# A change to a kernel

A Trainium2 kernel in raw Bass for eight cores. Each change is traced through the code before it is run; then its result is given, and at the end why.

## The inputs

From the reference program:

~~~python
D_MODEL = 1024
BATCH = 8
SEQ = 2048
DEPTH = 4
GRID_W = 64
HEAD_DIM = 64
N_Q_HEADS = 8
N_KV_HEADS = 2
Q_GROUP = N_Q_HEADS // N_KV_HEADS
ATTN_DIM = N_Q_HEADS * HEAD_DIM
KV_DIM = N_KV_HEADS * HEAD_DIM
Q_BLOCK = 128
ROPE_THETA = 10000.0
ROPE_AXIS_DIM = HEAD_DIM // 2
CONV_HEADS = 8
CONV_DIM = CONV_HEADS * HEAD_DIM
IN_DIM = ATTN_DIM + 2 * KV_DIM + 3 * CONV_DIM
MIX_DIM = ATTN_DIM + CONV_DIM
POOL_WINDOWS = (2, 4, 8, 16)
POOL_GROUP = D_MODEL // len(POOL_WINDOWS)
D_FF = 2816
N_EVEN = (DEPTH + 1) // 2
N_ODD = DEPTH // 2
RMS_EPS = 1e-6
kernel_name = "hybrid_attn_shortconv_pool_convffn_encoder"
def setup_inputs(seed: int = 0) -> dict:
    key = jax.random.key(seed)
    ks = jax.random.split(key, 12)
    f32 = jnp.float32
    x = jax.random.normal(ks[0], (BATCH, SEQ, D_MODEL), f32)
    norm_g = 1.0 + 0.05 * jax.random.normal(ks[1], (DEPTH, 4, D_MODEL), f32)
    mix_w_in = jax.random.normal(ks[2], (N_EVEN, D_MODEL, IN_DIM), f32) * D_MODEL ** -0.5
    q_norm_g = 1.0 + 0.05 * jax.random.normal(ks[3], (N_EVEN, HEAD_DIM), f32)
    k_norm_g = 1.0 + 0.05 * jax.random.normal(ks[4], (N_EVEN, HEAD_DIM), f32)
    sconv_w = jax.random.normal(ks[5], (N_EVEN, 3, CONV_DIM), f32) * 3 ** -0.5
    mix_w_out = jax.random.normal(ks[6], (N_EVEN, MIX_DIM, D_MODEL), f32) * MIX_DIM ** -0.5
    pool_w = jax.random.normal(ks[7], (N_ODD, len(POOL_WINDOWS), POOL_GROUP, POOL_GROUP), f32) * POOL_GROUP ** -0.5
    pool_scale = 1.0 + 0.1 * jax.random.normal(ks[8], (N_ODD, D_MODEL), f32)
    ffn_w_up = jax.random.normal(ks[9], (DEPTH, D_MODEL, 2 * D_FF), f32) * D_MODEL ** -0.5
    ffn_conv_w = jax.random.normal(ks[10], (DEPTH, 3, 2 * D_FF), f32) * 3 ** -0.5
    ffn_w_down = jax.random.normal(ks[11], (DEPTH, D_FF, D_MODEL), f32) * D_FF ** -0.5
    return {"x": x, "norm_g": norm_g, "mix_w_in": mix_w_in, "q_norm_g": q_norm_g,
            "k_norm_g": k_norm_g, "sconv_w": sconv_w, "mix_w_out": mix_w_out,
            "pool_w": pool_w, "pool_scale": pool_scale, "ffn_w_up": ffn_w_up,
            "ffn_conv_w": ffn_conv_w, "ffn_w_down": ffn_w_down}
~~~

## The kernel

This version passes the check below. Parts that the changes do not touch are left out, as marked.

~~~python
import itertools
from contextlib import ExitStack
import numpy as np
import concourse.bass as bass
import concourse.mybir as mybir
from concourse.bass_utils import run_bass_kernel_spmd
F32 = mybir.dt.float32
BF16 = mybir.dt.bfloat16
AF = mybir.ActivationFunctionType
ALU = mybir.AluOpType
S = 2048
D = 1024
NCH = 8
DFF = 2816
NFC = 22
DEPTH = 4
# ... lines 17 to 19 left out
SB_END = 229344
GR = 32
PERM64 = np.array([(d + 16) if (d % 32) < 16 else (d - 16) for d in range(64)])
POOL_W = (2, 4, 8, 16)
# ... lines 24 to 27 left out
        self.off = {}
    def add(self, name, ncols):
        self.off[name] = self.n
# ... lines 31 to 47 left out
    for gi in range(4):
# ... lines 49 to 52 left out
PL = make_prm_layout()
def fm(vec, nchunk):
    return np.ascontiguousarray(vec.reshape(nchunk, 128).T)
def pack_prm(norm_g, q_norm_g, k_norm_g, sconv_w, pool_scale, ffn_conv_w):
    prm = np.zeros((128, PL.n), np.float32)
# ... lines 58 to 77 left out
    for o_ in range(2):
        o = PL.off[f"psc{o_}"]
        prm[:, o:o + 8] = fm(pool_scale[o_], 8)
    for gi in range(4):
# ... lines 82 to 113 left out
    for base in (768 + 512, 768 + 1024, 768):
# ... lines 115 to 122 left out
def pack_w_out(w):
    return np.ascontiguousarray(w.reshape(8, 128, 8, 128).transpose(2, 1, 0, 3).reshape(8, 128, 1024))
def pack_w_up(w):
    u = w[:, :DFF].reshape(8, 128, NFC, 128)
    g = w[:, DFF:].reshape(8, 128, NFC, 128)
# ... lines 128 to 134 stand in the diff
    __slots__ = ("ap", "space", "lo", "hi", "p0", "p1")
    def __init__(self, ap, space, lo, hi, p0, p1):
        self.ap, self.space, self.lo, self.hi, self.p0, self.p1 = ap, space, lo, hi, p0, p1
class Buf:
    def __init__(self, t, space, off, ncols, es):
        self.t, self.space, self.off, self.ncols, self.es = t, space, off, ncols, es
    def __call__(self, c0, c1, p0=0, p1=128):
# ... lines 142 to 179 left out
class Prog:
# ... lines 181 to 183 left out
        self.sb_top = SB_BASE
# ... lines 185 to 188 left out
        self.at = {"sb": [[set() for _ in range(nsb)] for _ in range(2)],
                   "ps": [[set() for _ in range(nps)] for _ in range(2)]}
# ... lines 191 to 194 left out
        self.bias = 0
    def alloc(self, ncols, dtype, name=None):
        es = 4 if dtype == F32 else 2
        nbytes = (ncols * es + 31) // 32 * 32
        off = self.sb_top
        self.sb_top += nbytes
        assert self.sb_top <= SB_END, f"SBUF overflow {self.sb_top}"
        self.nbuf += 1
        t = self.nc.alloc_sbuf_tensor_at(f"{name or 'b'}_{self.nbuf}", [128, ncols], dtype, offset=off)
        return Buf(t, "sb", off, ncols, es)
    def alloc_at(self, off, ncols, dtype, name=None):
        es = 4 if dtype == F32 else 2
        self.nbuf += 1
        t = self.nc.alloc_sbuf_tensor_at(f"{name or 'b'}_{self.nbuf}", [128, ncols], dtype, offset=off)
        return Buf(t, "sb", off, ncols, es)
# ... lines 210 to 223 left out
    def add(self, eng, fn, reads=(), writes=(), dma=None, cost=100.0, table=None):
# ... lines 225 to 232 left out
        op.eng = eng
# ... lines 234 to 365 left out
    def emit(self):
        nc = self.nc
        with ExitStack() as st:
# ... lines 369 to 377 left out
            for eng in by_eng:
                seen = {}
                for op in by_eng[eng]:
                    last = {}
                    for p in op.deps:
                        po = self.ops[p]
                        key = ("d", po.dsem) if po.is_dma else ("e", po.eng)
                        at = po.dval if po.is_dma else place[p]
# ... lines 386 to 400 left out
            def run(engname, e):
                for op, last in plan[engname]:
                    need = []
                    for key, (_, p) in last:
                        sem = dsem[key[1]] if key[0] == "d" else esem[key[1]]
                        need.append((sem, self.ops[p].sigval))
# ... lines 407 to 419 left out
            with nc.Block() as block:
                @block.tensor
                def _(e):
                    run("pe", e)
                @block.scalar
                def _(e):
                    run("act", e)
                @block.vector
                def _(e):
                    run("dve", e)
                @block.gpsimd
                def _(e):
                    run("pool", e)
                @block.sync
                def _(e):
# ... lines 435 to 439 left out
    return n
def act_ns(out, ptrs):
    return 110.0 + 90.0 * ptrs + 0.833 * width(out)
def dve_ns(out, psum):
# ... lines 444 to 449 stand in the diff
    def __call__(self, c0, c1, p0=0, p1=128):
        assert 0 <= c0 < c1 <= self.ncols
        return self.parent(self.base + c0, self.base + c1, p0, p1)
class DummyBuf:
    def __call__(self, c0, c1, p0=0, p1=128):
        return View(None, "sb", 0, 0, p0, p1)
class Builder:
    def __init__(self, layers, plan=None):
        self.layers = layers
# ... lines 459 to 462 left out
        P = Prog(nc)
        P.record = plan is None
        self.P = P
        dt = nc.dram_tensor
        self.d_x = dt("xT", [NCH, 128, S], F32, kind="ExternalInput").ap()
        self.d_prm = dt("prm", [128, PL.n], F32, kind="ExternalInput").ap()
        self.d_cos = dt("cosT", [128, S], F32, kind="ExternalInput").ap()
        self.d_sin = dt("sinT", [128, S], F32, kind="ExternalInput").ap()
        self.d_win = dt("w_in", [2, NIN, 128, 1024], F32, kind="ExternalInput").ap()
# ... lines 472 to 478 stand in the diff
        self.xT = P.alloc(NCH * S, F32, "xT")
        self.HW = S + 2
        self.hT = P.alloc(NCH * self.HW, BF16, "hT")
        self.prm = P.alloc(PL.n, F32, "prm")
# ... lines 483 to 506 stand in the diff
    def xt(self, c, t0, t1):
        return self.xT(c * S + t0, c * S + t1)
    def ht(self, c, t0, t1):
        return self.hT(c * self.HW + t0 + 1, c * self.HW + t1 + 1)
# ... lines 511 to 513 left out
    def mm(self, out, lhsT, rhs, start, stop, cost=None):
        self.P.add("pe", lambda e: e.matmul(out.ap, lhsT.ap, rhs.ap, start=start, stop=stop),
                   reads=[lhsT, rhs], writes=[out],
                   cost=max(60.0, 2.5 + width(out) / 2.4) if cost is None else cost)
    def act(self, out, in_, func, bias=None, scale=1.0):
        reads = [in_]
        kw = {}
        if bias is not None:
            reads.append(bias)
            kw["bias"] = bias.ap
        if isinstance(scale, View):
            reads.append(scale)
            kw["scale"] = scale.ap
        else:
            kw["scale"] = float(scale)
        op = self.P.add("act", lambda e: e.activation(out=out.ap, in_=in_.ap, func=func, **kw),
                   reads=reads, writes=[out], cost=act_ns(out, len(reads) - 1), table=TABLE.get(func))
        op.rank = op.idx + self.P.bias + self.act_bias
# ... lines 532 to 535 left out
    def tt(self, eng, out, in0, in1, op):
        self.P.add(eng, lambda e: e.tensor_tensor(out=out.ap, in0=in0.ap, in1=in1.ap, op=op),
                   reads=[in0, in1], writes=[out], cost=self.ew_ns(eng, out, (in0, in1)))
    def stt(self, eng, out, in0, scalar, in1, op0, op1):
        reads = [in0, in1]
        if isinstance(scalar, View):
            reads.append(scalar)
            sc = scalar.ap
        else:
            sc = float(scalar)
        self.P.add(eng, lambda e: e.scalar_tensor_tensor(out=out.ap, in0=in0.ap, scalar=sc, in1=in1.ap, op0=op0, op1=op1),
                   reads=reads, writes=[out], cost=self.ew_ns(eng, out, (in0, in1)) + 40.0)
    def ts(self, eng, out, in0, s1, op0, s2=None, op1=None):
        reads = [in0]
        a1 = s1
        if isinstance(s1, View):
            reads.append(s1)
            a1 = s1.ap
        a2 = s2
        if isinstance(s2, View):
            reads.append(s2)
            a2 = s2.ap
        if op1 is None:
            self.P.add(eng, lambda e: e.tensor_scalar(out=out.ap, in0=in0.ap, scalar1=a1, scalar2=None, op0=op0),
                       reads=reads, writes=[out], cost=self.ew_ns(eng, out, (in0,)))
        else:
            self.P.add(eng, lambda e: e.tensor_scalar(out=out.ap, in0=in0.ap, scalar1=a1, scalar2=a2, op0=op0, op1=op1),
                       reads=reads, writes=[out], cost=self.ew_ns(eng, out, (in0,)))
    def recip(self, out, in_):
        self.P.add("dve", lambda e: e.reciprocal(out=out.ap, in_=in_.ap), reads=[in_], writes=[out], cost=100.0 + 6.37 * width(out))
    def memset(self, eng, out, val):
        self.P.add(eng, lambda e: e.memset(out.ap, val), writes=[out])
    def copy(self, eng, out, in_):
        self.P.add(eng, lambda e: e.tensor_copy(out=out.ap, in_=in_.ap), reads=[in_], writes=[out],
                   cost=self.ew_ns(eng, out, (in_,)))
# ... lines 571 to 573 left out
                   cost=dve_ns(out, False) + 60.0)
    def dma_in(self, queue, out, src_ap, key):
        self.P.add(queue, lambda e: e.dma_start(out=out.ap, in_=src_ap), writes=[out], dma=key,
# ... lines 577 to 592 stand in the diff
    def w_get(self, src_fn, ncols):
        if self.plan is None:
            self.w_reqs.append((src_fn, ncols))
            return self.dummy
        i = self.w_next_get
        self.w_next_get += 1
        assert self.plan[i][1] == ncols
# ... lines 600 to 610 stand in the diff
        while self.w_next_issue < len(self.plan) and self.w_next_issue < self.w_next_get + self.W_AHEAD:
            j = self.w_next_issue
            src_fn, ncols = self.plan[j]
            size = ncols * 2
            lo = self.w_head
            if lo + size > self.WRING_BYTES:
                lo = 0
            hi = lo + size
# ... lines 619 to 623 left out
            buf = self.w_bufcache[key]
            semk = f"w{j % self.W_NSEM}"
            op = self.P.add("pool", (lambda sf, b, n: (lambda e: e.dma_start(out=b(0, n).ap, in_=sf())))(src_fn, buf, ncols),
                            writes=[buf(0, ncols)], dma=semk, cost=ncols * 128 * 2 / 130.0)
            prev = self.w_semlast.get(semk)
# ... lines 629 to 631 left out
            self.w_items[j] = (lo, hi, buf, op)
            self.w_head = hi
            self.w_next_issue += 1
# ... lines 635 to 642 stand in the diff
        self.memset("dve", self.ones(0, 128), 1.0)
        self.memset("dve", self.blk(0, 128), 0.0)
# ... lines 645 to 873 stand in the diff
        def nb():
            turn[0] += 1
            return turn[1][turn[0] % len(turn[1])]
# ... lines 877 to 880 left out
        def win_get(k):
            return self.w_get((lambda e_=e, k_=k: self.d_win[e_, k_]), 1024)
        def proj(bank, wsl, t0, n=512):
# ... lines 884 to 888 left out
        self.P.add("dve", lambda en: en.reduce_max(out=self.cst(2, 3).ap, in_=self.prm(oq, oq + 64).ap,
                                                   axis=mybir.AxisListType.X, apply_absolute_value=True),
                   reads=[self.prm(oq, oq + 64)], writes=[self.cst(2, 3)])
        self.P.add("dve", lambda en: en.reduce_max(out=self.cst(3, 4).ap, in_=self.prm(ok, ok + 64).ap,
                                                   axis=mybir.AxisListType.X, apply_absolute_value=True),
# ... lines 894 to 901 stand in the diff
            self.dma_in("sp", ct(0, 512), self.d_cos[:, t0:t0 + 512], "cos0")
            self.dma_in("sp", stb(0, 512), self.d_sin[:, t0:t0 + 512], "sin0")
        def rope(wsl, tt, gname, j):
# ... lines 905 to 918 stand in the diff
            self.tt("pool", t1(0, 512), t1(0, 512), t2(0, 512), ALU.add)
            if j is not None:
                self.tt("dve", qT(j * S + t0, j * S + t0 + 512), t1(0, 512), r(0, 512), ALU.mult)
# ... lines 922 to 926 left out
        def values(wv, tk):
            b = nb()
            for kc in range(NCH):
                self.mm(self.bank(b, 0, 128), self.ht(kc, tk * 128, tk * 128 + 128),
                        wv(kc * 128, kc * 128 + 128), kc == 0, kc == NCH - 1)
# ... lines 932 to 943 stand in the diff
            wgb = win_get(13 + c)
            for tt in range(4):
# ... lines 946 to 952 stand in the diff
            for tt in range(4):
# ... lines 954 to 965 stand in the diff
            for d in range(NCH):
                wsl = self.w_get((lambda e_=e, d_=d: self.d_wout[e_, d_]), 1024)
                b = ybanks[d % len(ybanks)]
# ... lines 969 to 976 stand in the diff
                    self.copy("dve", evv, self.bank(b))
                    self.tt("pool", sq(0, 512), evv, evv, ALU.mult)
                else:
                    self.act(sq(0, 512), self.bank(b), AF.Square)
                    self.act(evv, self.bank(b), AF.Copy, scale=gv)
                if pend is not None:
                    self.mm(self.bank(sbank), self.ones(0, 128), pend(0, 512), d == 1, False)
                    yield
# ... lines 985 to 991 stand in the diff
                if shadow:
                    self.stt("dve", evv, evv, self.pc(f"g{li}_1", d), r(0, 512), ALU.mult, ALU.mult)
                    self.tt("dve", xv, xv, evv, ALU.add)
                else:
# ... lines 996 to 1002 stand in the diff
                else:
# ... lines 1004 to 1029 stand in the diff
            yield from queries(2)
            have[0] = 2
            yield from conv(2)
# ... lines 1033 to 1035 left out
        def outs():
            while landed[0] < 1:
                yield
            yield from outproj(0, (6,), 7, True, evs[0])
        landed = [0]
        fill = itertools.chain(rest(), outs())
# ... lines 1042 to 1053 stand in the diff
            g = j // 2
            sb0 = (i % 2) * 2
            for hh in range(2):
                p0, p1 = hh * 64, hh * 64 + 64
# ... lines 1058 to 1060 left out
            pt = ptbig[i % 3]
# ... lines 1062 to 1064 left out
        def pv_step(i):
            j, qt, kc = steps[i]
            g = j // 2
            pt = ptbig[i % 3]
# ... lines 1069 to 1079 left out
        for i in range(len(steps) + 1):
            if i < len(steps):
                j, qt, kc = steps[i]
# ... lines 1083 to 1092 left out
            if i >= 1:
                P.bias = -4000
                pv_step(i - 1)
# ... lines 1096 to 1104 stand in the diff
def get_builder(layers):
    key = tuple(layers)
    if key not in _CACHE:
# ... lines 1108 to 1144 left out
~~~

## The check

Each version is built for the chip and then run in the instruction-level simulator with its race detector on. The run must end, and the outputs must be finite and agree with the reference within bounds. A version can fail by a data race, a semaphore race, a deadlock, NaN or inf, wrong values, a read of memory that it has not written, or a refusal by the build. The simulator fills memory that was never written with NaN and refuses most reads of bytes that still belong to an earlier tile. The race detector takes semaphore waits and drains, with what follows from them, as order. Queue order serves between TensorE's matmuls and transposes, except in the row-tile case below; on another engine it does not order a compute instruction's write after an earlier compute instruction's read, whatever the distance. It also counts as data races, when nothing orders them, two engines on one PSUM bank and 32-partition quadrant, reads included; two matmuls from different row tiles of one tiling mode into one bank and quadrant; and two Pool instructions in which different Q7 cores both read or both write the same 16 partitions, the cores being counted from each operand's start partition. A wait on an engine's compute instruction covers its earlier compute instructions. Most reads of SBUF or PSUM bytes last written under another tensor's name are refused, padding included.

## Change 1, to the kernel above

~~~diff
--- before.py
+++ after.py
@@ -128,7 +128,7 @@
     ug = np.stack([u, g], axis=3)
     return np.ascontiguousarray(ug.transpose(2, 1, 0, 3, 4).reshape(NFC, 128, 2048))
 def pack_w_dn(w):
-    return np.ascontiguousarray(w.reshape(NFC, 128, 1024))
+    return np.ascontiguousarray(w.reshape(2, 11, 128, 8, 128).transpose(3, 0, 2, 1, 4).reshape(16, 128, 1408))
 def pack_w_pool(w):
     return np.ascontiguousarray(w.reshape(4, 2, 128, 256).transpose(0, 2, 1, 3).reshape(4, 128, 512))
 class View:
@@ -444,6 +444,7 @@
     return (200.0 if psum else 160.0) + 1.042 * width(out)
 def pool_ns(out):
     return 120.0 + 2.33 * width(out)
+WMAX = 688
 class Sub:
     def __init__(self, parent, base, ncols):
         self.parent, self.base, self.ncols = parent, base, ncols
@@ -472,7 +473,7 @@
         self.d_wout = dt("w_out", [2, 8, 128, 1024], F32, kind="ExternalInput").ap()
         self.d_wpool = dt("w_pool", [2, 4, 128, 512], F32, kind="ExternalInput").ap()
         self.d_wup = dt("w_up", [DEPTH, NFC, 128, 2048], F32, kind="ExternalInput").ap()
-        self.d_wdn = dt("w_dn", [DEPTH, NFC, 128, 1024], F32, kind="ExternalInput").ap()
+        self.d_wdn = dt("w_dn", [DEPTH, 16, 128, 1408], F32, kind="ExternalInput").ap()
         self.d_y = dt("yT", [NCH, 128, S], F32, kind="ExternalOutput").ap()
         pst = nc.alloc_psum_tensor("ps", [128, 4096], F32)
         self.ps = Buf(pst, "ps", 0, 4096, 4)
@@ -483,24 +484,50 @@
         self.ones = P.alloc(128, BF16, "ones")
         self.blk = P.alloc(128, BF16, "blk")
         self.cst = P.alloc(8, F32, "cst")
-        self.sqbig = P.alloc(8 * 512, BF16, "sqb")
-        self.sqb = [Sub(self.sqbig, k * 512, 512) for k in range(8)]
-        self.sqi = 0
-        self.tmp = [P.alloc(512, F32, "tmp") for _ in range(8)]
+        self.pgt = P.alloc(8, F32, "pgt")
+        self.psw = P.alloc(8, F32, "psw")
+        self.hsave = P.alloc(64, F32, "hsave")
         self.w_init()
-        self.tmi = 0
-        self.phase_base = P.sb_top
+        o = P.sb_top
+        self.sq_off = o
+        o += 8192
+        self.tmp_off = o
+        o += 4 * 4 * WMAX + 2 * 4 * WMAX
+        self.act_off = o
+        o += 30720
+        self.ev_off = o
+        o += 8 * 4 * WMAX
+        self.mix_off = o
+        assert o + 8192 <= SB_END, o
+        self.sqr = [P.alloc_at(self.sq_off + k * 2 * WMAX, WMAX, BF16, "sq") for k in range(4)]
+        self.ugr = [P.alloc_at(self.tmp_off + k * 4 * WMAX, WMAX, F32, "ug") for k in range(4)]
+        self.nrr = [P.alloc_at(self.tmp_off + (4 + k) * 4 * WMAX, WMAX, F32, "nr") for k in range(2)]
+        self.evs = [P.alloc_at(self.ev_off + k * 4 * WMAX, WMAX, F32, "ev") for k in range(8)]
+        self.actb = P.alloc_at(self.act_off, NFC * WMAX, BF16, "act")
+        self.turn = {}
         self.uid = 0
         self.act_bias = 0
+        self.store_out = False
+        self.out_ops = []
+        self.side = None
+        self.light = False
+        self.ev_free = NCH
         self.build()
+    def nxt(self, name, of):
+        k = self.turn.get(name, -1) + 1
+        self.turn[name] = k
+        return of[k % len(of)]
+    def unit(self, u, h, off=0):
+        ap = self.ps.t[0:128, u * 1024:(u + 1) * 1024].rearrange("p (a c) -> p a c", a=2)[:, :, off:off + h]
+        return View(ap, "ps", u * 4096, u * 4096 + 4096, 0, 128)
+    def two(self, v):
+        return View(v.ap.rearrange("p (a c) -> p a c", a=2), v.space, v.lo, v.hi, v.p0, v.p1)
+    def pair(self, u, n, buf):
+        if n <= 512:
+            return self.bank(2 * u, 0, n), buf(0, n)
+        return self.unit(u, n // 2), self.two(buf(0, n))
     def bank(self, b, c0=0, c1=512, p0=0, p1=128):
         return self.ps(b * 512 + c0, b * 512 + c1, p0, p1)
-    def nsq(self):
-        self.sqi = (self.sqi + 1) % len(self.sqb)
-        return self.sqb[self.sqi]
-    def ntmp(self):
-        self.tmi = (self.tmi + 1) % len(self.tmp)
-        return self.tmp[self.tmi]
     def pc(self, name, c=0):
         o = PL.off[name] + c
         return self.prm(o, o + 1)
@@ -577,16 +604,15 @@
                    cost=width(out) * 128 * 4 / 180.0)
     def dma_out(self, queue, dst_ap, in_, key):
         return self.P.add(queue, lambda e: e.dma_start(out=dst_ap, in_=in_.ap), reads=[in_], dma=key, cost=width(in_) * 128 * 4 / 180.0)
-    WRING_BYTES = 18432
-    W_AHEAD = 6
-    W_NSEM = 8
+    WRING_BYTES = 17920
+    W_AHEAD = 10
+    W_NSEM = 12
     def w_init(self):
         self.wbase = self.P.alloc(self.WRING_BYTES // 2, BF16, "wring")
         self.w_reqs = []
         self.w_next_get = 0
         self.w_next_issue = 0
         self.w_head = 0
-        self.w_dead = 0
         self.w_items = {}
         self.w_bufcache = {}
         self.w_semlast = {}
@@ -600,11 +626,10 @@
         self.w_fill()
         assert i in self.w_items, "weight ring too small for live set"
         return self.w_items[i][2]
-    def w_release(self):
+    def w_release(self, buf):
         if self.plan is None:
             return
-        self.w_dead = self.w_next_get
-        for k in [k for k in self.w_items if k < self.w_dead]:
+        for k in [k for k in self.w_items if k < self.w_next_get and self.w_items[k][2] is buf]:
             del self.w_items[k]
         self.w_fill()
     def w_fill(self):
@@ -635,8 +660,6 @@
     def build(self):
         P = self.P
         self.dma_in("sp", self.prm(0, PL.n), self.d_prm, "prm")
-        self.store_out = False
-        self.out_ops = []
         for tt in range(4):
             for c in range(NCH):
                 self.dma_in("sp", self.xt(c, tt * 512, tt * 512 + 512), self.d_x[c][:, tt * 512:tt * 512 + 512], f"x{tt}_{c}")
@@ -645,229 +668,261 @@
         self.memset("dve", self.blk(0, 64, 0, 64), 1.0)
         self.memset("dve", self.blk(64, 128, 64, 128), 1.0)
         self.memset("dve", self.cst(0, 1), EPS)
+        for c in range(NCH):
+            self.memset("pool", self.hT(c * self.HW, c * self.HW + 1), 0.0)
+            self.memset("pool", self.hT(c * self.HW + S + 1, c * self.HW + S + 2), 0.0)
         for li in self.layers:
-            P.sb_top = self.phase_base
             if li % 2 == 0:
                 self.attn_mixer(li)
             else:
-                self.pool_mixer(li)
-            P.sb_top = self.phase_base
+                self.pool_setup(li)
             self.ffn(li)
+        self.drain()
         fin = P.add("sp", None)
         fin.deps = [o.idx for o in self.out_ops]
         if self.plan is not None:
             P.emit()
-    def x_rstd(self, t0, n, statbank, out=None):
+    def pull(self, k):
+        while k > 0 and self.side is not None:
+            k -= 1
+            if next(self.side, 0) == 0:
+                self.side = None
+    def drain(self):
+        while self.side is not None:
+            self.pull(64)
+    def stat_mm(self, u, sq, n, first, last):
+        if n <= 512:
+            self.mm(self.bank(2 * u, 0, n), self.ones(0, 128), sq(0, n), first, last)
+            return
+        h = n // 2
+        for a in range(2):
+            self.mm(self.bank(2 * u + a, 0, h), self.ones(0, 128), sq(a * h, a * h + h), first, last)
+    def rstd(self, u, n, out):
+        pv, t = self.pair(u, n, self.nxt("nr", self.nrr))
+        self.act(t, pv, AF.Ln, bias=self.cst(0, 1), scale=1.0 / D)
+        self.act(out, View(t.ap if n <= 512 else t.ap.rearrange("p a c -> p (a c)"), t.space, t.lo, t.hi, 0, 128), AF.Exp, scale=-0.5)
+    def x_stat(self, u, x0, n):
         for c in range(NCH):
-            sq = self.nsq()
-            xv = self.xt(c, t0, t0 + n)
-            self.act(sq(0, n), xv, AF.Square)
-            self.mm(self.bank(statbank, 0, n), self.ones(0, 128), sq(0, n), c == 0, c == NCH - 1)
-        return self.rsqrt_bank(statbank, n, 1.0 / D, out=out)
-    def rsqrt_bank(self, statbank, n, scale, out=None):
-        ln = self.ntmp()
-        self.act(ln(0, n), self.bank(statbank, 0, n), AF.Ln, bias=self.cst(0, 1), scale=scale)
-        if out is not None:
-            self.act(out, ln(0, n), AF.Exp, scale=-0.5)
-            return None
-        r = self.ntmp()
-        self.act(r(0, n), ln(0, n), AF.Exp, scale=-0.5)
-        return r
-    def prenorm_pads(self):
+            sq = self.nxt("sq", self.sqr)
+            self.act(sq(0, n), self.xt(c, x0, x0 + n), AF.Square)
+            self.stat_mm(u, sq, n, c == 0, c == NCH - 1)
+            yield 1
+    def prenorm(self, gname, x0, n, u=3):
+        yield from self.x_stat(u, x0, n)
+        r = self.nxt("nr", self.nrr)
+        self.rstd(u, n, r(0, n))
+        yield 1
         for c in range(NCH):
-            self.memset("pool", self.hT(c * self.HW, c * self.HW + 1), 0.0)
-            self.memset("pool", self.hT(c * self.HW + S + 1, c * self.HW + S + 2), 0.0)
-    def prenorm_tile(self, gname, tt):
-        t0 = tt * 512
-        r = self.x_rstd(t0, 512, 6 + (tt % 2))
-        for c in range(NCH):
-            self.stt("dve", self.ht(c, t0, t0 + 512), self.xt(c, t0, t0 + 512),
-                     self.pc(gname, c), r(0, 512), ALU.mult, ALU.mult)
-    def prenorm_to_hT(self, gname):
-        self.prenorm_pads()
-        for tt in range(4):
-            self.prenorm_tile(gname, tt)
-    def post_evac(self, ybank, n, d, gname, scale=None, on_act=False, comb=None):
-        evv = self.ev[d](0, n)
-        sq = self.nsq()
-        if scale is None:
-            self.act(sq(0, n), self.bank(ybank, 0, n), AF.Square)
-            if on_act:
-                self.act(evv, self.bank(ybank, 0, n), AF.Copy, scale=self.pc(gname, d))
-            else:
-                self.ts("dve", evv, self.bank(ybank, 0, n), self.pc(gname, d), ALU.mult)
-        else:
-            self.act(sq(0, n), self.bank(ybank, 0, n), AF.Square, scale=scale)
-            if on_act:
-                self.act(evv, self.bank(ybank, 0, n), AF.Copy, scale=comb)
-            else:
-                self.ts("dve", evv, self.bank(ybank, 0, n), self.pc(gname, d), ALU.mult, scale, ALU.mult)
-        return sq
-    def post_apply(self, statbank, t0, n):
-        r = self.rsqrt_bank(statbank, n, 1.0 / D)
+            self.stt("dve", self.ht(c, x0, x0 + n), self.xt(c, x0, x0 + n), self.pc(gname, c), r(0, n), ALU.mult, ALU.mult)
+            yield 1
+    def evac(self, u, d, n, su, gain, scale=None, last=None):
+        sq = self.nxt("sq", self.sqr)
+        pv, sv = self.pair(u, n, sq)
+        self.act(sv, pv, AF.Square, scale=1.0 if scale is None else scale)
+        pv, ev = self.pair(u, n, self.evs[d])
+        self.act(ev, pv, AF.Copy, scale=gain)
+        self.stat_mm(su, sq, n, d == 0, d == NCH - 1)
+    def post(self, su, x0, n, store=False):
+        r = self.nxt("nr", self.nrr)
+        self.rstd(su, n, r(0, n))
+        yield 1
+        self.ev_free = 0
         for d in range(NCH):
-            evv = self.ev[d](0, n)
-            self.tt("dve", evv, evv, r(0, n), ALU.mult)
-            xv = self.xt(d, t0, t0 + n)
-            self.tt("dve", xv, xv, evv, ALU.add)
-            if self.store_out:
-                self.out_ops.append(self.dma_out("sp", self.d_y[d][:, t0:t0 + n], xv, f"y{t0}_{d}"))
-    def pool_mixer(self, li):
+            ev = self.evs[d](0, n)
+            xv = self.xt(d, x0, x0 + n)
+            self.tt("dve", ev, ev, r(0, n), ALU.mult)
+            yield 1
+            self.tt("dve" if store and d % 2 else "pool", xv, xv, ev, ALU.add)
+            self.ev_free = d + 1
+            yield 1
+            if store:
+                self.out_ops.append(self.dma_out("sp", self.d_y[d][:, x0:x0 + n], xv, f"y{x0}_{d}"))
+    def pool_setup(self, li):
+        o = li // 2
+        po_, go_ = PL.off[f"psc{o}"], PL.off[f"g{li}_1"]
+        for gi in range(4):
+            self.ts("dve", self.psw(2 * gi, 2 * gi + 2), self.prm(po_ + 2 * gi, po_ + 2 * gi + 2), 1.0 / POOL_W[gi], ALU.mult)
+        self.tt("dve", self.pgt(0, 8), self.psw(0, 8), self.prm(go_, go_ + 8), ALU.mult)
+    OB = (0, 680, 1364, 2048)
+    def pool_part(self, li, k, b0, b1):
         P = self.P
         o = li // 2
-        PADW = 8
-        W = S + 2 * PADW
-        self.ev = [P.alloc(512, F32, "ev") for _ in range(8)]
-        hf = [P.alloc(W, F32, "hf") for _ in range(2)]
-        sa = [P.alloc(W, F32, "sa")]
-        sb = [P.alloc(W, F32, "sb")]
-        rfull = P.alloc(S, F32, "rfull")
-        pgt = P.alloc(8, F32, "pgt")
-        po_, go_ = PL.off[f"psc{o}"], PL.off[f"g{li}_1"]
-        self.tt("dve", pgt(0, 8), self.prm(po_, po_ + 8), self.prm(go_, go_ + 8), ALU.mult)
-        for b in hf:
-            self.memset("pool", b(0, PADW), 0.0)
-            self.memset("pool", b(PADW + S, W), 0.0)
-        for tt in range(4):
-            self.x_rstd(tt * 512, 512, 6 + (tt % 2), out=rfull(tt * 512, tt * 512 + 512))
+        n = b1 - b0
+        o0, o1 = self.OB[k], self.OB[k + 1]
+        m = o1 - o0
+        WB = 700
+        off = self.mix_off
+        rb = P.alloc_at(off, 32 + WMAX, F32, "rb")
+        hb = [P.alloc_at(off + 2880 + q * 8 * WB, WB, F32, "hb") for q in range(2)]
+        sm = [P.alloc_at(off + 2880 + q * 8 * WB + 4 * WB, WB, F32, "sm") for q in range(2)]
+        assert off + 2880 + 16 * WB <= SB_END, off + 2880 + 16 * WB - SB_END
+        if k > 0:
+            q = self.pool_n
+            self.copy("dve", rb(0, 32), rb(q, q + 32))
+        self.pool_n = n
+        yield from self.x_stat(3, b0, n)
+        self.rstd(3, n, rb(32, 32 + n))
+        yield 1
         for c in range(NCH):
             gi = c // 2
             w = POOL_W[gi]
-            h = hf[c % 2]
-            A = sa[0]
-            B = sb[0]
-            for hh in range(2):
-                t0 = hh * 1024
-                self.stt("dve", h(PADW + t0, PADW + t0 + 1024), self.xt(c, t0, t0 + 1024), self.pc(f"g{li}_0", c),
-                         rfull(t0, t0 + 1024), ALU.mult, ALU.mult)
-            def lvl(dst, src, lo, hi, s0, s1, eng):
-                half = (lo + hi) // 2
-                for (a, b_) in ((lo, half), (half, hi)):
-                    self.tt(eng, dst(a + PADW, b_ + PADW), src(a + s0 + PADW, b_ + s0 + PADW),
-                            src(a + s1 + PADW, b_ + s1 + PADW), ALU.add)
-            lvl(A, h, -7, S + 7, -1, 0, "dve")
-            cur = A
-            if w >= 4:
-                lvl(B, A, -6, S + 6, -1, 1, "dve")
-                cur = B
-            if w >= 8:
-                lvl(A, B, -4, S + 4, -2, 2, "dve")
-                cur = A
-            if w >= 16:
-                lvl(B, A, 0, S, -4, 4, "dve")
-                cur = B
-            nl = w // 2
-            ol = PL.off[f"pfl{gi}"]
-            self.tt("dve", cur(PADW, PADW + nl), cur(PADW, PADW + nl), self.prm(ol, ol + nl), ALU.mult)
+            h, A = hb[c % 2], sm[c % 2]
+            t1 = min(o1 + 8, b1)
+            def at(buf, a, b):
+                return buf(a - o0 + 8, b - o0 + 8)
+            if k == 0:
+                self.memset("pool", h(0, 8), 0.0)
+            else:
+                self.copy("pool", h(0, 8), self.hsave(c * 8, c * 8 + 8))
+            if k == 2:
+                self.memset("pool", h(8 + m, 16 + m), 0.0)
+            self.stt("dve", at(h, o0, t1), self.xt(c, o0, t1), self.pc(f"g{li}_0", c),
+                     rb(o0 - b0 + 32, t1 - b0 + 32), ALU.mult, ALU.mult)
+            yield 1
+            if k < 2:
+                self.copy("pool", self.hsave(c * 8, c * 8 + 8), at(h, o1 - 8, o1))
+            eng = "dve" if c % 2 else "pool"
+            ext = {2: (0,), 4: (1, 0), 8: (3, 2, 0), 16: (7, 6, 4, 0)}[w]
+            move = 0
+            for lv, e in enumerate(ext):
+                lo, hi = o0 - e, o1 + e
+                if lv == 0:
+                    self.tt(eng, at(A, lo, hi), at(h, lo - 1, hi - 1), at(h, lo, hi), ALU.add)
+                    self.act(at(h, o0, o1), at(h, o0, o1), AF.Copy, scale=float(w))
+                else:
+                    d = 1 << (lv - 1)
+                    self.tt(eng, at(A, lo - move - d, hi - move - d), at(A, lo - move - d, hi - move - d),
+                            at(A, lo - move + d, hi - move + d), ALU.add)
+                    move += d
+                yield 1
+            if k == 0:
+                nl = w // 2
+                ol = PL.off[f"pfl{gi}"]
+                self.tt("dve", at(A, -move, nl - move), at(A, -move, nl - move), self.prm(ol, ol + nl), ALU.mult)
             nr = w // 2 - 1
-            if nr > 0:
+            if k == 2 and nr > 0:
                 orr = PL.off[f"pfr{gi}"]
-                self.tt("dve", cur(PADW + S - nr, PADW + S), cur(PADW + S - nr, PADW + S), self.prm(orr, orr + nr), ALU.mult)
-            for hh in range(2):
-                t0 = hh * 1024
-                self.stt("dve", self.ht(c, t0, t0 + 1024), cur(PADW + t0, PADW + t0 + 1024), 1.0 / w,
-                         h(PADW + t0, PADW + t0 + 1024), ALU.mult, ALU.subtract)
-        yb = 0
-        wp = [self.w_get((lambda o_=o, g_=gi: self.d_wpool[o_, g_]), 512) for gi in range(4)]
-        for tt in range(4):
-            t0 = tt * 512
-            sb_ = 6 + (tt % 2)
-            pend = None
-            for d in range(NCH):
-                gi, dd = d // 2, d % 2
-                b = yb % 6
-                yb += 1
-                for cc in range(2):
-                    self.mm(self.bank(b), wp[gi](cc * 256 + dd * 128, cc * 256 + dd * 128 + 128),
-                            self.ht(2 * gi + cc, t0, t0 + 512), cc == 0, cc == 1)
-                sq = self.post_evac(b, 512, d, f"g{li}_1", scale=self.pc(f"psc{o}", d), on_act=True, comb=pgt(d, d + 1))
-                if pend is not None:
-                    self.mm(self.bank(sb_), self.ones(0, 128), pend[0](0, 512), pend[1] == 0, False)
-                pend = (sq, d)
-            self.mm(self.bank(sb_), self.ones(0, 128), pend[0](0, 512), False, True)
-            self.post_apply(sb_, t0, 512)
-        self.w_release()
-        self.prenorm_to_hT(f"g{li}_2")
+                self.tt("dve", at(A, S - nr - move, S - move), at(A, S - nr - move, S - move), self.prm(orr, orr + nr), ALU.mult)
+            self.tt("pool", self.ht(c, o0, o1), at(A, o0 - move, o1 - move), at(h, o0, o1), ALU.subtract)
+            yield 1
+        hm = m // 2
+        for gi in range(4):
+            wp = self.w_get((lambda o_=o, g_=gi: self.d_wpool[o_, g_]), 512)
+            for dd in range(2):
+                d = 2 * gi + dd
+                u = self.nxt("unit", self.ring)
+                for a in range(2):
+                    for cc in range(2):
+                        self.mm(self.bank(2 * u + a, 0, hm), wp(cc * 256 + dd * 128, cc * 256 + dd * 128 + 128),
+                                self.ht(2 * gi + cc, o0 + a * hm, o0 + a * hm + hm), cc == 0, cc == 1)
+                self.evac(u, d, m, 3, self.pgt(d, d + 1), scale=self.psw(d, d + 1))
+                yield 1
+            self.w_release(wp)
+        yield from self.post(3, o0, m)
+        yield from self.prenorm(f"g{li}_2", o0, m)
     def ffn(self, li):
-        P = self.P
-        self.store_out = (li == self.layers[-1])
-        self.ev = [P.alloc(512, F32, "ev") for _ in range(8)]
-        actb = P.alloc(NFC * 1024, BF16, "act")
         fo = PL.off[f"fcw{li}"]
+        odd = li % 2 == 1
+        cuts = (0, 688, 1372, 2048)
+        heads = (0, 686, 1370, 2048)
+        last = li == self.layers[-1]
         def cw(tap, ch):
             return self.prm(fo + tap * 44 + ch, fo + tap * 44 + ch + 1)
-        tiles = [(0, 342), (342, 342), (684, 340)]
-        pair = 0
-        pend_tail = [None]
-        for hf in range(2):
-            base = hf * 1024
+        def after(k):
+            x0, n = cuts[k], cuts[k + 1] - cuts[k]
+            yield from self.post(2, x0, n, store=last)
+            if last:
+                return
+            if odd:
+                yield from self.prenorm(f"g{li + 1}_0", heads[k], heads[k + 1] - heads[k])
+            else:
+                yield from self.pool_part(li + 1, k, cuts[k], cuts[k + 1])
+        for k in range(3):
+            x0, n = cuts[k], cuts[k + 1] - cuts[k]
+            h = n // 2
+            self.ring = (0, 1, 2)
+            late = None
             for c in range(NFC):
                 wsl = self.w_get((lambda l_=li, c_=c: self.d_wup[l_, c_]), 2048)
-                for (st_, n) in tiles:
-                    t0 = base + st_
-                    bu = (pair % 3) * 2
-                    bg = bu + 1
-                    pair += 1
-                    for kc in range(NCH):
-                        self.mm(self.bank(bu, 0, n + 2), wsl(kc * 256, kc * 256 + 128), self.ht(kc, t0 - 1, t0 + n + 1),
-                                kc == 0, kc == NCH - 1)
-                    for kc in range(NCH):
-                        self.mm(self.bank(bg, 0, n + 2), wsl(kc * 256 + 128, kc * 256 + 256), self.ht(kc, t0 - 1, t0 + n + 1),
-                                kc == 0, kc == NCH - 1)
-                    tu = self.ntmp()
-                    tg = self.ntmp()
-                    gl = self.ntmp()
-                    self.act(tu(0, n), self.bank(bu, 1, n + 1), AF.Copy, scale=cw(1, c))
-                    self.act(tg(0, n), self.bank(bg, 1, n + 1), AF.Copy, scale=cw(1, NFC + c))
-                    self.stt("dve", tu(0, n), self.bank(bu, 0, n), cw(0, c), tu(0, n), ALU.mult, ALU.add)
-                    self.stt("dve", tg(0, n), self.bank(bg, 0, n), cw(0, NFC + c), tg(0, n), ALU.mult, ALU.add)
-                    self.stt("dve", tu(0, n), self.bank(bu, 2, n + 2), cw(2, c), tu(0, n), ALU.mult, ALU.add)
-                    self.stt("dve", tg(0, n), self.bank(bg, 2, n + 2), cw(2, NFC + c), tg(0, n), ALU.mult, ALU.add)
-                    if pend_tail[0] is not None:
-                        pend_tail[0]()
-                    def tail(gl=gl, tg=tg, tu=tu, n=n, c=c, st_=st_):
-                        self.act(gl(0, n), tg(0, n), AF.Gelu_apprx_tanh)
-                        self.tt("pool", actb(c * 1024 + st_, c * 1024 + st_ + n), gl(0, n), tu(0, n), ALU.mult)
-                    pend_tail[0] = tail
-                self.w_release()
-            if pend_tail[0] is not None:
-                pend_tail[0]()
-                pend_tail[0] = None
-            for t2 in range(2):
-                a0 = t2 * 512
-                t0 = base + a0
-                for c in range(NFC):
-                    wsl = self.w_get((lambda l_=li, c_=c: self.d_wdn[l_, c_]), 1024)
-                    for d in range(NCH):
-                        self.mm(self.bank(d), wsl(d * 128, d * 128 + 128), actb(c * 1024 + a0, c * 1024 + a0 + 512),
-                                c == 0, c == NFC - 1)
-                    self.w_release()
-                prev = None
-                first = True
-                for d in (7, 0, 1, 2, 3, 4, 5, 6):
-                    sq = self.post_evac(d, 512, d, f"g{li}_3")
-                    if prev is not None:
-                        self.mm(self.bank(7), self.ones(0, 128), prev(0, 512), first, False)
-                        first = False
-                    prev = sq
-                self.mm(self.bank(7), self.ones(0, 128), prev(0, 512), False, True)
-                self.post_apply(7, t0, 512)
+                got = []
+                for ug in range(2):
+                    u = self.nxt("unit", self.ring)
+                    for a in range(2):
+                        t0 = x0 + a * h
+                        for kc in range(NCH):
+                            self.mm(self.bank(2 * u + a, 0, h + 2), wsl(kc * 256 + ug * 128, kc * 256 + ug * 128 + 128),
+                                    self.ht(kc, t0 - 1, t0 + h + 1), kc == 0, kc == NCH - 1)
+                    t = self.nxt("ug", self.ugr)
+                    t2 = self.two(t(0, n))
+                    ch = c + ug * NFC
+                    self.act(t2, self.unit(u, h, 1), AF.Copy, scale=cw(1, ch))
+                    self.stt("dve", t2, self.unit(u, h, 0), cw(0, ch), t2, ALU.mult, ALU.add)
+                    self.stt("dve", t2, self.unit(u, h, 2), cw(2, ch), t2, ALU.mult, ALU.add)
+                    got.append(t)
+                    self.pull(1 if self.light else 2)
+                self.w_release(wsl)
+                if late is not None:
+                    late()
+                def late(tu=got[0], tg=got[1], c=c):
+                    self.act(tg(0, n), tg(0, n), AF.Gelu_apprx_tanh)
+                    self.tt("pool", self.actb(c * n, c * n + n), tg(0, n), tu(0, n), ALU.mult)
+            late()
+            for d in range(NCH):
+                u = d % 2
+                self.ring = (1 - u,)
+                for q in range(2):
+                    wsl = self.w_get((lambda l_=li, i_=2 * d + q: self.d_wdn[l_, i_]), 1408)
+                    for c in range(11):
+                        cc = q * 11 + c
+                        for a in range(2):
+                            self.mm(self.bank(2 * u + a, 0, h), wsl(c * 128, c * 128 + 128),
+                                    self.actb(cc * n + a * h, cc * n + a * h + h), cc == 0, cc == NFC - 1)
+                    self.w_release(wsl)
+                    self.pull(4)
+                while self.side is not None and self.ev_free <= d:
+                    self.pull(1)
+                self.evac(u, d, n, 2, self.pc(f"g{li}_3", d))
+            self.drain()
+            self.side = after(k)
+            self.ev_free = 0
+            self.pull(1)
+            self.light = odd
     def attn_mixer(self, li):
         P = self.P
         e = li // 2
-        self.prenorm_to_hT(f"g{li}_0")
-        qT = P.alloc(4 * S, BF16, "qT")
-        kT = P.alloc(2 * S, BF16, "kT")
+        A = self.act_off
+        qT = P.alloc_at(A, 4 * S, BF16, "qT")
+        kT = P.alloc_at(A + 16384, 2 * S, BF16, "kT")
+        ct = P.alloc_at(A + 24576, 512, F32, "cos")
+        stb = P.alloc_at(A + 26624, 512, F32, "sin")
+        convT = P.alloc_at(self.ev_off, 4 * S, BF16, "convT")
+        z = P.alloc_at(self.ev_off + 16384, S + 2, F32, "z")
         VW = 16 * 2 * 128
-        vaug = P.alloc(VW, BF16, "vaug")
-        convT = P.alloc(4 * S, BF16, "convT")
-        late = P.sb_top
-        z = P.alloc(S + 2, F32, "z")
-        ct = P.alloc(512, F32, "cos")
-        stb = P.alloc(512, F32, "sin")
-        P.sb_top = late
-        evs = [[P.alloc(512, F32, "ev") for _ in range(8)], [P.alloc_at(kT.off + k * 2048, 512, F32, "ev") for k in range(8)]]
+        V = self.ev_off + 24608
+        vaug = P.alloc_at(V, VW, BF16, "vaug")
+        assert V + 10240 <= SB_END and A + 30720 <= self.ev_off
+        offs = [A + 24576, A + 26624, A + 28672] + [self.ev_off + 16384 + 2048 * k for k in range(4)] + [V + 8192]
+        ev0 = [P.alloc_at(v, 512, F32, "ev") for v in offs]
+        offs = [A + 16384 + 2048 * k for k in range(4)] + [V + 2048 * k for k in range(4)]
+        ev1 = [P.alloc_at(v, 512, F32, "ev") for v in offs]
+        evs = [ev0, ev1]
+        small = [P.alloc_at(self.tmp_off + 2048 * k, 512, F32, "tmp") for k in range(8)]
+        num, den = small[0], small[1]
+        ptbig = [P.alloc_at(self.sq_off + 2048 * k, 1024, BF16, "pt") for k in range(3)]
+        sq2 = [P.alloc_at(self.sq_off + 6144 + 1024 * k, 512, BF16, "sq") for k in range(2)]
         so = PL.off[f"scw{e}"]
+        early = small[:5] + [ev0[2], ev0[7]]
+        tmps = [early]
+        def ntmp():
+            return self.nxt("tmp", tmps[0])
+        def nsq():
+            return self.nxt("sq2", sq2)
+        def rsq(bank, scale):
+            ln = ntmp()
+            self.act(ln(0, 512), self.bank(bank), AF.Ln, bias=self.cst(0, 1), scale=scale)
+            r = ntmp()
+            self.act(r(0, 512), ln(0, 512), AF.Exp, scale=-0.5)
+            return r
         fill_banks = (6, 7)
         lead_banks = (0, 1, 2, 3, 4, 5)
         turn = [0, lead_banks]
@@ -894,8 +949,6 @@
                    reads=[self.prm(ok, ok + 64)], writes=[self.cst(3, 4)])
         self.tt("dve", self.cst(1, 2), self.cst(2, 3), self.cst(3, 4), ALU.mult)
         self.ts("dve", self.cst(1, 2), self.cst(1, 2), -8.0, ALU.mult)
-        self.memset("pool", z(0, 1), 0.0)
-        self.memset("pool", z(S + 1, S + 2), 0.0)
         self.memset("pool", vaug(0, VW), 1.0)
         def tables(tt):
             t0 = tt * 512
@@ -905,14 +958,14 @@
             t0 = tt * 512
             b1, b3 = nb(), nb()
             yield from proj(b1, wsl, t0)
-            sq = self.nsq()
+            sq = nsq()
             self.act(sq(0, 512), self.bank(b1), AF.Square)
-            t1 = self.ntmp()
-            t2 = self.ntmp()
+            t1 = ntmp()
+            t2 = ntmp()
             self.ts("dve", t1(0, 512), self.bank(b1), self.pc(gname), ALU.mult)
             self.mm(self.bank(b3), self.blk(0, 128), sq(0, 512), True, True)
             yield
-            r = self.rsqrt_bank(b3, 512, 1.0 / 64)
+            r = rsq(b3, 1.0 / 64)
             self.shuffle(t2(0, 512), t1(0, 512))
             self.tt("dve", t1(0, 512), t1(0, 512), ct(0, 512), ALU.mult)
             self.tt("pool", t2(0, 512), t2(0, 512), stb(0, 512), ALU.mult)
@@ -932,12 +985,13 @@
             for g in range(2):
                 o = (tk * 2 + g) * 128
                 self.act(vaug(o, o + 64), self.bank(b, g * 64, g * 64 + 64), AF.Copy)
-        def queries(tt):
-            tables(tt)
+        def queries(tt, load=True):
+            if load:
+                tables(tt)
             for j in range(4):
                 wm = win_get(j)
                 yield from rope(wm, tt, f"gq{e}", j)
-                self.w_release()
+                self.w_release(wm)
         def conv(c):
             wgc = win_get(5 + c)
             wci = win_get(9 + c)
@@ -946,7 +1000,7 @@
                 t0 = tt * 512
                 b1, b2 = nb(), nb()
                 yield from proj(b1, wgc, t0)
-                g = self.ntmp()
+                g = ntmp()
                 self.copy("dve", g(0, 512), self.bank(b1))
                 yield from proj(b2, wci, t0)
                 self.tt("dve", z(1 + t0, 1 + t0 + 512), self.bank(b2), g(0, 512), ALU.mult)
@@ -954,12 +1008,13 @@
                 t0 = tt * 512
                 b3 = nb()
                 yield from proj(b3, wgb, t0)
-                t = self.ntmp()
+                t = ntmp()
                 self.ts("dve", t(0, 512), z(1 + t0, 1 + t0 + 512), self.prm(so + 4 + c, so + 4 + c + 1), ALU.mult)
                 self.stt("dve", t(0, 512), z(t0, t0 + 512), self.prm(so + c, so + c + 1), t(0, 512), ALU.mult, ALU.add)
                 self.stt("dve", t(0, 512), z(t0 + 2, t0 + 514), self.prm(so + 8 + c, so + 8 + c + 1), t(0, 512), ALU.mult, ALU.add)
                 self.tt("dve", convT(c * S + t0, c * S + t0 + 512), self.bank(b3), t(0, 512), ALU.mult)
-            self.w_release()
+            for w in (wgc, wci, wgb):
+                self.w_release(w)
         def outproj(tt, ybanks, sbank, shadow, ev):
             t0 = tt * 512
             pend = None
@@ -969,8 +1024,8 @@
                 for kc in range(NCH):
                     self.mm(self.bank(b), wsl(kc * 128, kc * 128 + 128), mixT(kc, t0, t0 + 512), kc == 0, kc == NCH - 1)
                     yield
-                self.w_release()
-                sq = self.nsq()
+                self.w_release(wsl)
+                sq = nsq()
                 evv = ev[d](0, 512)
                 gv = self.pc(f"g{li}_1", d)
                 if shadow:
@@ -985,7 +1040,7 @@
                 pend = sq
             self.mm(self.bank(sbank), self.ones(0, 128), pend(0, 512), False, True)
             yield
-            r = self.rsqrt_bank(sbank, 512, 1.0 / D)
+            r = rsq(sbank, 1.0 / D)
             for d in range(NCH):
                 evv = ev[d](0, 512)
                 xv = self.xt(d, t0, t0 + 512)
@@ -996,7 +1051,7 @@
                     self.tt("dve", evv, evv, r(0, 512), ALU.mult)
                     self.tt("pool", xv, xv, evv, ALU.add)
             for c in range(NCH):
-                sq = self.nsq()
+                sq = nsq()
                 xv = self.xt(c, t0, t0 + 512)
                 if shadow:
                     self.tt("pool", sq(0, 512), xv, xv, ALU.mult)
@@ -1004,26 +1059,38 @@
                     self.act(sq(0, 512), xv, AF.Square)
                 self.mm(self.bank(sbank), self.ones(0, 128), sq(0, 512), c == 0, c == NCH - 1)
                 yield
-            r = self.rsqrt_bank(sbank, 512, 1.0 / D)
+            r = rsq(sbank, 1.0 / D)
             for c in range(NCH):
                 self.stt("dve", self.ht(c, t0, t0 + 512), self.xt(c, t0, t0 + 512),
                          self.pc(f"g{li}_2", c), r(0, 512), ALU.mult, ALU.mult)
         def drain(it):
             for _ in it:
                 pass
-        wk = win_get(4)
-        wv = win_get(17)
         for tt in range(4):
+            if li == self.layers[0]:
+                drain(self.prenorm(f"g{li}_0", tt * 512, 512, u=3))
+            elif tt == 2:
+                self.drain()
+            if tt == 2:
+                tmps[0] = small[2:]
+                self.memset("pool", z(0, 1), 0.0)
+                self.memset("pool", z(S + 1, S + 2), 0.0)
+            wk = win_get(4)
+            wv = win_get(17)
             tables(tt)
-            drain(rope(wk, tt, f"gk{e}", None))
+            for _ in rope(wk, tt, f"gk{e}", None):
+                self.pull(1)
             for tk in range(tt * 4, tt * 4 + 4):
                 values(wv, tk)
-        self.w_release()
-        drain(queries(0))
+                self.pull(2)
+            self.w_release(wk)
+            self.w_release(wv)
+            if tt < 2:
+                for _ in queries(tt, False):
+                    self.pull(1)
         turn[1] = fill_banks
         have = [0]
         def rest():
-            yield from queries(1)
             have[0] = 1
             yield from conv(0)
             yield from conv(1)
@@ -1042,12 +1109,6 @@
         steps = [(j, qt, kc) for qt in range(4) for j in range(4) for kc in range(16)]
         RATE = 2.75
         credit = [0.0]
-        ptbig = [Sub(self.sqbig, k * 1024, 1024) for k in range(3)]
-        self.sqb = [Sub(self.sqbig, k * 512, 512) for k in range(6, 8)]
-        num = P.alloc_at(self.tmp[0].off, 512, F32, "num")
-        den = P.alloc_at(self.tmp[1].off, 512, F32, "den")
-        tmps = self.tmp
-        self.tmp = tmps[2:]
         self.act_bias = -8000
         def qk_step(i):
             j, qt, kc = steps[i]
@@ -1096,9 +1157,6 @@
                 P.bias = 0
         drain(fill)
         self.act_bias = 0
-        self.tmp = tmps
-        self.sqb = [Sub(self.sqbig, k * 512, 512) for k in range(8)]
-        self.prenorm_pads()
         for tt in range(1, 4):
             drain(outproj(tt, (0, 1, 2, 3, 4), 5 + tt % 3, False, evs[tt % 2]))
 _CACHE = {}
~~~

### Trace

1. Hunks in the diff's order.
 - `pack_w_dn` becomes 16 slabs of 1408 columns. `WMAX = 688` is new, and `d_wdn` is reshaped to match.
 - `__init__`: `pgt`, `psw` and `hsave` are allocated once. `sqr`, `ugr`, `nrr`, `evs` and `actb` are placed once with `alloc_at` in fixed areas. `unit`, and `pair` for more than 512 columns, give views over two PSUM banks; `two` splits a buffer's view to match.
 - Weight ring: 17920 bytes, 10 ahead, 12 semaphores; `w_release(buf)` frees one item.
 - `build`: the hT pads are cleared once, and side work runs from a generator through `pull` and `drain`.
 - `x_stat`, `rstd`, `prenorm`, `evac` and `post` replace the earlier helpers (stat units 2 and 3, rings `nr` and `sq`).
 - `pool_part` replaces `pool_mixer` in three pieces, with `rb`, `hb` and `sm` at `mix_off`.
 - `ffn`: three pieces cut at 0, 688, 1372, 2048, with side work `after(k)`.
 - `attn_mixer`: all buffers placed by `alloc_at`; prenorm is folded into the `tt` loop.

2. Down weights. Does slab `2*d + q` hold the right tiles? The reshape (2, 11, 128, 8, 128) is transposed to (d, q, p, c, column). Slab 2d+q, column block c is then row chunk q*11+c for output chunk d. The code uses `cc = q * 11 + c` with `wsl(c * 128, ...)`, which matches.

3. Space. From `sq_off` the areas are 8192, then 6*2752 = 16512, then 30720, then 8*2752 = 22016, then the pool area 2880 + 16*700 = 14080. `__init__` asserts only 8192 past `mix_off`, but `pool_part` asserts its own 14080. `SB_BASE` and `PL.n` are not printed, so the total cannot be formed. `actb` needs 22*688*2 = 30272 of 30720 and fits. In attention `vaug` starts at `ev_off + 24608`, past the end of `evs` at 22016.

4. PSUM views. A piece of 688 has h = 344, so each bank holds h+2 = 346 columns. The last piece, 676, has h = 338. `unit` reports the whole 4096 bytes as its range, which is conservative for the tracker. The Trainium skill's page on PSUM limits one matmul output to one bank; each matmul names one bank, while only ScalarE and VectorE use the two-bank view. Both may read PSUM, and no Pool operand lies there.

5. Can the side work disturb an open accumulation? During the down phase the main path holds unit u = d%2 and stat unit 2. `self.ring = (1 - u,)` gives the side the other unit, and its stats use unit 3. `after(k)` reads unit 2 in the first `self.pull(1)`, before the next up loop can issue into unit 2. Groups stay in separate banks.

6. Does the side overwrite hT columns that the FFN still needs? Layer 0, k=1 starts at 688 and reads from 687; the side's piece 0 writes 0..680. k=2 reads from 1371; piece 1 writes 680..1364. For odd layers `heads` stops at 686 and 1370, also below. In layer 1, k=0 reads up to 689 while piece 2 (1364..2048) is pending, and k=1 comes after `self.drain()`. These ranges close.

7. Are `evs` reused too early? `evac` of chunk d waits in `while self.side is not None and self.ev_free <= d`, and `post` raises `ev_free` after its last read of chunk d. For the reads of a `post` under way, that line closes it.

8. Attention overlaps. `nrr` occupies `tmp_off` + 11008 to 16512. `early` uses `small[:5]`, ending at 10240, so the layer-2 side work keeps its `nrr` while tt is 0 or 1. At tt=2, `self.drain()` comes before `tmps[0] = small[2:]` and before the memsets of `z`, a buffer that overlaps `evs`. `sq2` starts at `sq_off` + 6144, past the end of `sqr` at 5504. Each temporary is written under its own name before it is read. `mixT` is among lines left out.

9. `pool_part`, first trip: layer 1, k=0, b0=0, b1=688, o1=680. `rb = P.alloc_at(off, 32 + WMAX, F32, "rb")` creates 720 columns. `alloc_at` is printed in full: it does `self.nbuf += 1` and names the tensor `f"{name or 'b'}_{self.nbuf}"`. No cache is involved. `self.rstd(3, n, rb(32, 32 + n))` writes columns 32..720 under that name, say rb_a. `self.pool_n = n` keeps 688.
 The `h` window is complete: columns 0..8 by memset, 8..696 by the multiply with t1 = min(688, 688). For w=16 the level-0 read runs from o0-8 (column 0) to o1+7. In later levels the output starts exactly at in0 and in1 lies ahead, so an ascending pass is right.

10. Second trip: k=1, b0=688, o0=680. The generator body starts again, so `alloc_at` runs again and yields a different tensor, rb_b, on the same bytes. The next operation is `self.copy("dve", rb(0, 32), rb(q, q + 32))` with q = 688. It reads columns 688..720 through rb_b. Who wrote them under rb_b? Nothing has: the only earlier operation on rb_b would be this copy, and `rstd` comes after it. The last writer was k=0's `rstd`, through rb_a.
 The check refuses most reads of bytes last written under another tensor's name. The bytes themselves hold the wanted rstd values for x columns 656..688, so arithmetic alone would not reveal this; the ownership rule does.

11. Could the read be skipped or harmless? `if k > 0` is taken for k=1 and k=2, and layer 1 always follows layer 0 when the full depth runs. The carry is needed: `rb(o0 - b0 + 32, ...)` starts at column 24 for k=1. `hsave`, the other carry, is allocated once in `__init__` and keeps one name, so it closes. `hb` and `sm` are also renamed on each call, but each is filled before its reads.

12. Order around that copy. The byte tracker sees rb_a's write and rb_b's read at the same offsets, so they are presumably ordered and no race arises. The name, not the order, is at fault.

13. Weighing. The weight layout, PSUM units, hT ranges and `evs` reuse close on printed lines. Layer 0's attention and the first FFN piece show no earlier fault. The copy at the head of `pool_part` for k=1 is met on every schedule and reads stale-owned bytes. The forecast is a refused read of another tensor's data, category G. The remaining doubt is the unprinted space total and hidden builder lines.

Verdict before the run: it reads memory that it has not written, or goes out of bounds (chance of passing: 5 in 100).

### Result

The version was refused by the build.

~~~text
AssertionError: SBUF tensor sm_69_111 offset=220720 not aligned to 32
  line 688, in pull: if next(self.side, 0) == 0:
  line 839, in after: yield from self.pool_part(li + 1, k, cuts[k], cuts[k + 1])
  line 757, in pool_part: sm = [P.alloc_at(off + 2880 + q * 8 * WB + 4 * WB, WB, F32, "sm") for q in range(2)]
  line 208, in alloc_at: t = self.nc.alloc_sbuf_tensor_at(f"{name or 'b'}_{self.nbuf}", [128, ncols], dtype, offset=off)
~~~

## Trying a fix

The build refuses `sm_69_111` because its byte offset, 220720, is not a multiple of 32: 220720 = 32*6897 + 16. With `WB = 700` one buffer takes 4*700 = 2800 bytes, which is 87*32 + 16. For q = 0 the offset of `sm` is `off + 2880 + 2800`, so `off` is 215040 and aligned, and the half unit comes from `WB`; `hb` steps by 5600 bytes, which is aligned. The change set this off by placing the buffers by hand. The repair needs a width of at least 684 + 16 = 700 whose size is a multiple of 32 bytes, which 704 gives for all four buffers. Step 10 names a second slip at the same place: each call renames `rb`, whose tail is carried between pieces. One tensor made in `__init__` keeps its name.

~~~diff
--- before.py
+++ after.py
@@ -505,4 +505,5 @@
         self.evs = [P.alloc_at(self.ev_off + k * 4 * WMAX, WMAX, F32, "ev") for k in range(8)]
         self.actb = P.alloc_at(self.act_off, NFC * WMAX, BF16, "act")
+        self.rb = P.alloc_at(self.mix_off, 32 + WMAX, F32, "rb")
         self.turn = {}
         self.uid = 0
@@ -751,7 +752,7 @@
         o0, o1 = self.OB[k], self.OB[k + 1]
         m = o1 - o0
-        WB = 700
+        WB = 704
         off = self.mix_off
-        rb = P.alloc_at(off, 32 + WMAX, F32, "rb")
+        rb = self.rb
         hb = [P.alloc_at(off + 2880 + q * 8 * WB, WB, F32, "hb") for q in range(2)]
         sm = [P.alloc_at(off + 2880 + q * 8 * WB + 4 * WB, WB, F32, "sm") for q in range(2)]
~~~

The four buffers now start at 217920, 220736, 223552 and 226368, all multiples of 32. They end at 215040 + 2880 + 16*704 = 229184, within `SB_END` = 229344. The carry reads columns 688 to 720, then 684 to 716, each written by the previous `rstd` through the same `rb`. Later faults stay possible in the interleaved side work, the weight ring and the attention overlaps, none of which has been simulated in this version. A pass is the likelier result. Chance of passing: 77 in 100.

The patched version read memory that it had not written, or went out of bounds.

~~~text
RuntimeError: Attempt to read data for sbuf tensor psw_8_50 (id: 13) accessed memory that's uninitialized
~~~

### A second try, on top of the first

The run shows the alignment fault gone and another one, which it hid, now showing; the single `rb` is not yet tested, since this read comes before its first carry. The message names `psw` as read while uninitialized. `ffn(0)` builds `after(0)`, whose `pool_part(1, 0, ...)` calls `evac` with `scale=self.psw(d, d + 1)` and `self.pgt(d, d + 1)`. In `build`, `pool_setup(1)` runs only when the loop reaches li = 1, after `ffn(0)` has emitted pieces 0 and 1. Layer 3's first two pieces would likewise take layer 1's scales. The change moved the pool work forward into the preceding layer's FFN and left its setup behind. The setup for li + 1 has to stand before `ffn(li)`, and after layer li - 1's last pool piece has been drained.

~~~diff
--- before.py
+++ after.py
@@ -676,6 +676,6 @@
             if li % 2 == 0:
                 self.attn_mixer(li)
-            else:
-                self.pool_setup(li)
+                if li != self.layers[-1]:
+                    self.pool_setup(li + 1)
             self.ffn(li)
         self.drain()
~~~

`pool_setup(1)` now precedes `ffn(0)`, and `pool_setup(3)` precedes `ffn(2)`. Layer 1's last pool piece reads the old scales during `ffn(1)` piece 0, which ends in `self.drain()`, so the rewrite comes later in program order. `psw` and `pgt` serve all three pieces of one layer. No space is added. The `rb` carry, the right-hand edge masks and the overlaps in layer 2's attention are still unrun, and one of them could hide a fault. Chance of passing: 80 in 100.

The patched version passed the check.

The pass confirms the 32-byte starts and the earlier `pool_setup`; it was not run on a chip. The patch cures both faults for the check and keeps the three-piece pool mixer, giving up no overlap that the lines show. The single `rb` was not tested alone, so its need is not proven by a run. The setup could also stand at the head of `pool_part` under `k == 0`.

## Why change 1 failed

The first rule comes from the message: a tensor placed at a fixed SBUF offset as `alloc_at` places it here must start at a multiple of 32 bytes. The Trainium skill's SBUF page asks only for element alignment, which this offset meets. Before the change, `alloc` rounded each size with `(ncols * es + 31) // 32 * 32`, which kept its successive offsets on that grid.

The second rule is the check's: it refuses most reads of memory that the program has not written, and this read of `psw` is one of them. Work moved forward has to take its setup along. Before the change, `pool_mixer` wrote its own `pgt` ahead of its loops and read the scale straight from `prm`, so neither could be late.

On a chip. The build refuses this version, so no program exists and nothing reaches a chip.

The trace in hindsight. Step 3 formed 2880 + 16*700 as a size but never took each start modulo 32. Step 9 quoted `alloc_at` "in full" and looked only at the name. The new strides 1376 and 2752 are multiples of 32, so the 2800 in `sm` stands out.

The renaming of `rb` in step 10 is a separate likely fault that was never reached: the build stopped at the first piece, and the patched version makes `self.rb` once.

Step 13 finds no earlier fault and says that the copy for k = 1 is met on every schedule. Both are false: the build stopped before that copy, and the first try's run stopped at the read of `psw`. No step compared `self.pool_setup(li)` with the side work of the preceding `ffn`. The read of `psw` in the first piece's `evac` comes before the `rb` copy at k = 1.

To carry over. When a change places buffers by hand at computed SBUF offsets, take every start, including each stride inside a list, modulo 32 before counting the total space. When it also moves work into an earlier phase, look up where each small table that the work reads is written, and check that this still comes first.
